# A change to a kernel

A Trainium2 kernel in raw Bass. Each change is traced through the code before it is run; then its result is given, and at the end why.

## The inputs

From the reference program:

~~~python
D_MODEL = 1024
BATCH = 1
SEQ = 256
DEPTH = 2
MEM_LEN = 256
HEAD_DIM = 64
EPS = 1e-6
A_WIDTH = D_MODEL // 2
A_HEADS = A_WIDTH // HEAD_DIM
MOBA_BLOCK = 256
MOBA_TOPK = 3
MOBA_QCHUNK = 64
B_HEADS = 4
B_VW = D_MODEL // 4
B_DV = B_VW // B_HEADS
B_DK = B_DV // 2
B_KW = B_HEADS * B_DK
GATE_RANK = 16
GATE_TEMP = 16.0
GLA_CHUNK = 64
M_WIDTH = D_MODEL // 4
M_HEADS = 4
M_DH = M_WIDTH // M_HEADS
IN_SPLITS = (A_WIDTH, A_WIDTH, A_WIDTH, A_WIDTH,
             B_KW, B_KW, B_VW, B_VW, GATE_RANK,
             M_WIDTH, M_WIDTH)
IN_PROJ = sum(IN_SPLITS)
CHUNK = 64
N_MIXERS = 2
D_FF = 256 * ((8 * D_MODEL // 3 + 255) // 256)
RMS_EPS = 1e-6
L2_EPS = 1e-6
SC_WIDTH = 3
GDN_HEAD_DIM = 128
GDN_K_HEADS = D_MODEL // 128
GDN_V_HEADS = 2 * GDN_K_HEADS
GDN_KEY_DIM = GDN_K_HEADS * GDN_HEAD_DIM
GDN_VAL_DIM = GDN_V_HEADS * GDN_HEAD_DIM
GDN_CONV_WIDTH = 4
GDN_CONV_DIM = 2 * GDN_KEY_DIM + GDN_VAL_DIM
GDN_IN_DIM = GDN_CONV_DIM + GDN_VAL_DIM + 2 * GDN_V_HEADS
def setup_inputs(seed=0):
    out = dict(first_inputs(seed))
    for name, value in second_inputs(seed + 1).items():
        if name != "x":
            out[name + "_2"] = value
    return out
def setup_inputs(seed=0):
    import zlib
    import numpy as np
    out = dict(_drawn_inputs(seed))
    spreads = {}
    factors = {'g_q_moba': 8.0,
     'g_k_moba': 8.0,
     'b_gate_up': 2.892,
     'g_gla_out': 5.729,
     'g_mem': 8.0,
     'g_q_mem': 8.0,
     'g_k_mem': 8.0,
     'gdn_dt_bias_2': 64.0,
     'gdn_norm_w_2': 35.909,
     'gdn_a_log_2': 8.0}
    for name, (base, spread) in spreads.items():
        noise = np.random.default_rng([zlib.crc32(name.encode()), seed]).standard_normal(out[name].shape)
        drawn = base * np.exp(spread * noise) if base else spread * noise
        out[name] = __import__('jax').numpy.asarray(drawn.astype(out[name].dtype))
    for name, factor in factors.items():
        out[name] = (out[name] * factor).astype(out[name].dtype)
    return out
~~~

## The kernel

This version passes the check below. Parts that the changes do not touch are left out, as marked.

~~~python
import math
import numpy as np
import concourse.bass as bass
from concourse import mybir
from contextlib import ExitStack
F32 = mybir.dt.float32
F32R = mybir.dt.float32r
BF16 = mybir.dt.bfloat16
U8 = mybir.dt.uint8
ACT = mybir.ActivationFunctionType
ALU = mybir.AluOpType
AX = mybir.AxisListType
P = 128
T = 256
TT = T // P
# ... lines 16 to 18 left out
RING = 4
SLOT = 2048
LEAD = 2
class Chain:
    def __init__(self, eng, sem):
        self.eng, self.sem, self.n = eng, sem, 0
    def mark(self, ins):
        self.n += 1
        ins.then_inc(self.sem, 1)
    def sync(self):
        self.eng.wait_ge(self.sem, self.n)
# ... lines 30 to 34 left out
        self.sem, self.base = sem, base
    def __call__(self, n):
        return self.sem, self.base + n
class Net:
# ... lines 39 to 69 left out
        self.G = [self.ps(f"G{i}") for i in range(2)]
        self.M = [self.ps(f"M{i}") for i in range(2)]
# ... lines 72 to 93 left out
    def columns(self, ap, width=P, side=0):
        n, row = ap.shape[0], self.next_row[side]
        for at in range(0, P, width):
# ... lines 97 to 106 left out
    def sb(self, name, shape, dt=F32):
        t = self.ctx.enter_context(self.nc.sbuf_tensor(self.prefix + name, shape, dt))
        size = {BF16: 2, U8: 1}.get(dt, 4) * math.prod(shape[1:])
        if size % 64:
            self.ctx.enter_context(self.nc.sbuf_tensor(self.prefix + name + "_end", [P, 64 - size % 64], U8))
        return t
    def scratch_dram(self, name, shape):
        return self.nc.dram_tensor(name, shape, F32, kind="Internal").ap()
# ... lines 115 to 119 left out
        sem, base = self.shared[name]
# ... lines 121 to 124 left out
class Walk:
    def __init__(self, net, eng, chain_sem=None):
        self.net, self.eng, self.u = net, eng, 0
        self.chain = Chain(eng, chain_sem) if chain_sem is not None else None
    def load(self, dst_dims, src):
        u, net = self.u, self.net
# ... lines 131 to 133 left out
        for piece in range(2):
            if len(dst_dims) == 2:
                assert k % 2 == 0
                dst = net.raw[:, u % RING, piece * k * m // 2:(piece + 1) * k * m // 2]
                dst = dst.rearrange("p (k n) -> p k n", k=k // 2)
                part = src[:, piece * k // 2:(piece + 1) * k // 2, :]
            else:
                dst = net.raw[:, u % RING, 0:k * 2 * m].rearrange("p (k g n) -> p k g n", k=k, g=2)[:, :, piece, :]
                part = src[:, :, piece, :]
            self.eng.dma_start(dst, part).then_inc(net.raw_full[u % RING], 16)
        self.u += 1
    def split_hi(self, half=None, half_done=None):
        net, v, act = self.net, self.u, self.eng
# ... lines 147 to 154 left out
        ins = act.activation(net.w_hi[:, v % RING, part], net.raw[:, v % RING, part], ACT.Copy)
# ... lines 156 to 159 left out
    def split_lo(self, half=None, half_ready=None, half_done=None):
        net, v, dve = self.net, self.u, self.eng
# ... lines 162 to 170 left out
        ins = dve.tensor_tensor(net.w_lo[:, v % RING, part], net.raw[:, v % RING, part],
                                net.w_hi[:, v % RING, part].bitcast(F32), ALU.subtract)
# ... lines 173 to 177 left out
        net, pe = self.net, self.eng
# ... lines 179 to 189 left out
    def unit(self, x_hi, x_lo, k0, nk, width, banks, start, stop, pieces=1, quarter=None, ahead=0):
        net, u, pe = self.net, self.u + ahead, self.eng
# ... lines 192 to 205 left out
        net, u, pe = self.net, self.u, self.eng
# ... lines 207 to 221 left out
        net, pe = self.net, self.eng
# ... lines 223 to 231 left out
    def last_units(self, post, parts):
        net, pe = self.net, self.eng
        u = self.u
        for tt in range(TT):
            for n, (x_hi, x_lo, k0, ready) in enumerate(parts):
                if tt == 0:
                    pe.wait_ge(net.w_lo_ready, u + n + 1)
                    if ready is not None:
                        pe.wait_ge(*ready)
# ... lines 241 to 251 left out
class Pre:
    def __init__(self, net, name, g, before, x=None, x_hi=None, x_lo=None, root=True, direct=False):
        self.net, self.g = net, g
# ... lines 255 to 268 left out
        self.banks = [net.G[0], net.G[1], net.M[0], net.M[1]]
# ... lines 270 to 292 left out
        for k, at, tok, bank, g in self.columns(n):
# ... lines 294 to 297 left out
        for k, at, tok, bank, g in self.columns(n):
# ... lines 299 to 301 left out
    def kept_round(self, act, k, turned):
        act.activation(self.x_hi[:, k, :], turned[:, k, :], ACT.Copy, scale=self.g[:, k:k + 1]).then_inc(self.hi.sem, 1)
# ... lines 304 to 308 left out
    def round(self, w, n):
        w.eng.wait_ge(*self.gained(n + 1))
        w.eng.activation(self.part(self.x_hi, n), self.y(n), ACT.Copy).then_inc(self.hi.sem, 1)
# ... lines 312 to 314 left out
    def y(self, n):
        return self.net.tmp[:, n % 2, :].rearrange("p (k t) -> p k t", k=4)
    def gain(self, dve, n):
# ... lines 318 to 321 left out
        dve.tensor_tensor(self.y(n), self.banks[n][:, :].rearrange("p (k t) -> p k t", k=4),
                          self.g[:, 4 * h:4 * h + 4].unsqueeze(2).to_broadcast([P, 4, P]), ALU.mult)           .then_inc(self.gained.sem, 1)
# ... lines 324 to 336 left out
        act, net = w.eng, self.net
# ... lines 338 to 346 left out
class Post:
    def __init__(self, net, name, g_row, scale, brow_free):
        self.net, self.g_row, self.scale, self.brow_free = net, g_row, scale, brow_free
# ... lines 350 to 362 left out
        act, net = w.eng, self.net
# ... lines 364 to 369 left out
    def root(self, w, tt):
        act, net = w.eng, self.net
        act.wait_ge(*self.squared(2 * tt + 2))
        ss = net.post_ss[:, tt:tt + 1]
        w.chain(act.activation(ss, net.ss4[:, tt, 1:2], ACT.Copy, scale=1.0 / D, bias=EPS))
# ... lines 375 to 394 left out
    def weigh(self, dve, tt, c):
        net, bank = self.net, self.net.A[2 * tt + c][:, :]
        dve.wait_ge(*self.squared(2 * tt + c + 1))
        dve.scalar_tensor_tensor(out=bank, in0=bank, scalar=self.scale, in1=net.brow[:, c * 512:(c + 1) * 512],
                                 op0=ALU.mult, op1=ALU.mult).then_inc(self.scaled.sem, 1)
    def add(self, dve, tt):
        net = self.net
        dve.wait_ge(*self.r_ready(tt + 1))
        dve.wait_ge(*self.scaled(2 * tt + 2))
        for c in range(2):
            cols = net.x[:, tt, c * 512:(c + 1) * 512]
            dve.scalar_tensor_tensor(out=cols, in0=net.A[2 * tt + c][:, :], scalar=net.post_r[:, tt:tt + 1],
                                     in1=cols, op0=ALU.mult, op1=ALU.add).then_inc(self.x_ready.sem, 1)
# ... lines 408 to 431 left out
class Ffn:
    def __init__(self, net, name, w_gu, w_dn, pre_g, post_row, before, brow_free):
        self.net, self.w_gu, self.w_dn = net, w_gu, w_dn
        self.steps = w_dn.shape[0] // 256
        self.pre = Pre(net, name, pre_g, before)
        self.post = Post(net, name, post_row, 0.5, brow_free)
        self.x_ready = self.post.x_ready
# ... lines 439 to 445 stand in the diff
        self.h_hi = net.shared_sem("ffn_h_hi", self.steps)
        self.h_lo = net.shared_sem("ffn_h_lo", self.steps)
# ... lines 448 to 467 left out
    def sp(self, w):
        for unit in self.order:
            j = unit[1]
            if unit[0] == "g":
                kh = unit[2]
                src = self.w_gu[kh * 512:(kh + 1) * 512, :].rearrange("(k p) (g n) -> p k g n", p=P, g=2)
                w.load([4, 2, 256], src[:, :, :, j * 256:(j + 1) * 256])
            else:
                w.load([2, D], self.w_dn[j * 256:(j + 1) * 256, :].rearrange("(k p) n -> p k n", p=P))
    def banks(self, j):
        if j == 0:
            return self.net.A[0:2]
        return self.net.G if j % 2 else self.net.M
# ... lines 481 to 487 stand in the diff
            w.eng.wait_ge(*(self.hidden(j - 1) if j - 2 in self.by_blocks else self.h_lo(j - 1)))
        b0, b1 = self.banks(j)
        w.unit(net.x_hi, net.x_lo, 4 * kh, 4, 512, [[b0], [b1]], kh == 0, kh == 1)
    def turn(self, w, j):
        net, pe = self.net, w.eng
        if j in self.by_blocks:
# ... lines 494 to 496 left out
        for kk in range(2):
# ... lines 498 to 502 left out
        net = self.net
# ... lines 504 to 506 left out
        net, pe = self.net, w.eng
# ... lines 508 to 539 left out
    def move(self, w, j, half):
        act = w.eng
# ... lines 542 to 549 stand in the diff
                ins = act.activation(self.hT[32 * b:32 * b + 32, :, :, i, :].rearrange("p k t n -> p t k n"),
                                     self.hb[32 * i:32 * i + 32, :, :, b, :], ACT.Copy)
                if half == 0 or (i, b) != (3, 3):
                    w.chain.mark(ins)
                else:
                    ins.then_inc(self.h_moved.sem, 1)
    def hid_hi(self, w, j):
        act = w.eng
# ... lines 558 to 564 stand in the diff
        else:
            act.wait_ge(*self.h_turned(self.turns(j)))
            src = self.turn_bank(j)[:, :]
        act.activation(self.hT_hi[:, at:at + 2, :].rearrange("p k t -> p (k t)"), src, ACT.Copy).then_inc(self.h_hi.sem, 1)
    def act(self, w):
# ... lines 570 to 575 left out
        w.split_hi()
        act.wait_ge(*self.pre.r_ready(1))
# ... lines 578 to 591 stand in the diff
        self.post.act(w)
    def clamp(self, w, j):
        net, dve = self.net, w.eng
        dve.wait_ge(net.unit_used, self.unit_end["g", j, 1])
        for tt in range(TT):
            ins = dve.tensor_scalar(self.z[:, tt, :], self.banks(j)[tt][:, 0:256], net.r[:, tt:tt + 1], CLAMP,
                                    ALU.mult, ALU.max)
        ins.then_inc(self.clamped.sem, 1)
    def gate(self, w, j):
        net, dve = self.net, w.eng
        dve.wait_ge(*self.gated(j + 1))
        w.chain(dve.tensor_tensor(self.gs[:, :, :], self.z[:, :, :], self.e[:, :, :], ALU.mult))
        for tt in range(TT):
            ins = dve.scalar_tensor_tensor(out=self.h[:, tt, :], in0=self.banks(j)[tt][:, 256:512],
                                           scalar=net.r[:, tt:tt + 1], in1=self.gs[:, tt, :],
                                           op0=ALU.mult, op1=ALU.mult)
# ... lines 608 to 615 stand in the diff
        dve = w.eng
        dve.wait_ge(*self.h_hi(j + 1))
        at = 2 * (j % 2)
        src = self.hT[:, :, :, :, :].rearrange("p k t i n -> p (k t i n)") if j in self.by_blocks \
            else self.turn_bank(j)[:, :]
        dve.tensor_tensor(self.hT_lo[:, at:at + 2, :].rearrange("p k t -> p (k t)"), src,
                          self.hT_hi[:, at:at + 2, :].rearrange("p k t -> p (k t)").bitcast(F32),
                          ALU.subtract).then_inc(self.h_lo.sem, 1)
    def dve(self, w):
# ... lines 625 to 633 left out
        self.clamp(w, 0)
        w.split_lo()
# ... lines 636 to 648 stand in the diff
        self.post.dve(w)
HD = 64
HEADS_A, HEADS_M, HEADS_B = 8, 4, 4
# ... lines 652 to 825 left out
class Block:
    def __init__(self, net, name, l, dram, gain, before):
        self.net, self.l, self.x_before, self.name = net, l, (before[0] if l else None), name
# ... lines 829 to 835 left out
        self.before = before
# ... lines 837 to 839 left out
        self.steps = [tuple(x.split(":")) for x in (SECOND_ORDER if l else FIRST_ORDER)]
# ... lines 841 to 909 left out
        self.src = {"mk": (self.y["mem"][:, :, 0:256], 4), "qm": (self.y["m"][:, :, 0:256], 4),
                    "qa": (self.y["qa"][:, :, :], 8), "ka": (self.y["ka"][:, :, :], 8),
                    "gla": (self.cat[:, :, 512:768], 4)}
# ... lines 913 to 921 left out
    def pair(self, step):
# ... lines 923 to 934 left out
        net = self.net
# ... lines 936 to 942 left out
        for step in self.steps:
# ... lines 944 to 960 left out
    def pe(self, w):
        net, pe = self.net, w.eng
# ... lines 963 to 981 left out
        for step in self.steps:
# ... lines 983 to 1002 left out
            elif kind == "unit":
# ... lines 1004 to 1012 left out
                banks = [[net.A[i % 3]], [net.A[(i + 1) % 3]]]
                if c == "mem":
                    ready = self.mempre.groups.index((q // 2, h)) + 1 if self.prev is None else 4 * h + 4
                    pe.wait_ge(*self.mempre.lo(ready))
# ... lines 1017 to 1021 left out
            elif kind == "turn":
# ... lines 1023 to 1030 left out
                else:
                    src = self.src[y[0:2]][0]
# ... lines 1033 to 1093 left out
            elif kind == "scores":
                heads = [(use[1], take_g(use)) for use in self.pair(step)]
                if heads[0][0] < HEADS_A:
                    pair, qT, kT = heads[0][0] // 2, self.qaT, self.kaT
                    pe.wait_ge(*self.misc_free(self.misc_no(("turn", f"qa{pair // 2}")) + 1))
                    pe.wait_ge(*self.misc_free(self.misc_no(("turn", f"ka{pair // 2}")) + 1))
                    spans = [(0, P), (P, T)]
                else:
                    pe.wait_ge(*self.misc_free(self.misc_no(("turn", "qm")) + 1))
                    pair, qT, kT = (heads[0][0] - HEADS_A) // 2, self.qmT, self.kmT
# ... lines 1104 to 1167 left out
    def act(self, w):
        net, act = self.net, w.eng
        for step in self.steps:
# ... lines 1171 to 1183 left out
            elif kind == "keep" and self.prev is None:
# ... lines 1185 to 1187 left out
                act.activation(self.mempre.part(self.memT, n), bank, ACT.Copy).then_inc(net.mem_kept, 1)
# ... lines 1189 to 1191 left out
            elif kind == "xpre":
                if self.prev is None:
                    act.wait_ge(net.rows_turned, 2)
                    act.activation(net.cols[:, 0:2, :], net.A[2][:, 0:2 * P], ACT.Copy).then_inc(net.cols_ready, 1)
# ... lines 1196 to 1228 left out
            elif kind in ("turn", "z", "pturn", "cturn"):
# ... lines 1230 to 1249 left out
                else:
                    y = step[1]
                    dst = {"qa": self.qaT, "ka": self.kaT, "qm": self.qmT, "mk": self.kmT}[y[0:2]]
# ... lines 1253 to 1282 left out
            elif kind == "scores":
                for use in self.pair(step):
# ... lines 1285 to 1287 left out
                    for tt in range(TT):
                        if n < HEADS_A:
                            span = slice(0, P) if tt == 0 else slice(P, P + T)
                            src = self.Pb[:, i % 3, span]
                        else:
                            span = slice(tt * T, (tt + 1) * T)
                            src = net.G[self.g_no(use) % 2][:, span]
# ... lines 1295 to 1301 left out
        for step in self.steps:
# ... lines 1303 to 1306 left out
    def dve(self, w):
        net, dve = self.net, w.eng
        for step in self.steps:
# ... lines 1310 to 1335 left out
            elif kind == "norm1":
                y = step[1]
                i = self.norms.index(y)
                src, heads = self.src[y]
# ... lines 1340 to 1352 left out
            elif kind == "norm2":
                y = step[1]
                i = self.norms.index(y)
                src, heads = self.src[y]
# ... lines 1357 to 1364 left out
            elif step == ("turn", "rb"):
                m = self.misc_no(step)
                dve.wait_ge(*self.misc_done(m + 1))
                dve.tensor_copy(self.rbT[:, :], net.M[m % 2][0:RANK, 0:T]).then_inc(self.misc_free.sem, 1)
# ... lines 1369 to 1430 left out
            elif kind == "gfin":
# ... lines 1432 to 1437 left out
                dve.tensor_tensor(self.cat[:, :, 512:768], self.cat[:, :, 512:768],
                                  self.gate[:, :, 512:768], ALU.mult).then_inc(self.cat_part.sem, 1)
            elif kind == "scores":
                for use in self.pair(step):
# ... lines 1442 to 1446 left out
                    if n < HEADS_A:
                        logits = self.Pb[:, i % 3, 0:P + T]
                        slope = 2.0 ** (-8.0 * (n + 1) / HEADS_A)
                        w.chain(dve.scalar_tensor_tensor(out=logits, in0=net.neg_dist[:, :],
                                                         scalar=slope * HD ** 0.5, in1=bank[:, 0:P + T],
                                                         op0=ALU.mult, op1=ALU.add))
                        for tt, span in enumerate((slice(0, P), slice(P, P + T))):
                            w.chain.mark(dve.tensor_reduce(self.mx[:, i, tt:tt + 1], logits[:, span], AX.X, ALU.max))
                    else:
                        w.chain.mark(dve.tensor_reduce(self.mx[:, i, :],
                                                       bank[:, :].rearrange("p (t n) -> p t n", t=TT), AX.X, ALU.max))
                    w.chain.sync()
                    dve.tensor_scalar(self.nm[:, i, :], self.mx[:, i, :], -(HD ** -0.5), None, ALU.mult)\
                       .then_inc(self.maxed.sem, 1)
            elif kind == "join":
# ... lines 1462 to 1468 left out
                for tt in range(TT):
                    ins = dve.tensor_tensor(
                        self.cat[:, tt, at:at + 4 * HD].rearrange("p (h d) -> p h d", d=HD),
                        net.A[3][:, tt * T:(tt + 1) * T].rearrange("p (h d) -> p h d", d=HD),
                        self.rr[:, tt, i0:i0 + 4].unsqueeze(2).to_broadcast([P, 4, HD]), ALU.mult)
                    if tt == 0:
                        w.chain.mark(ins)
                ins.then_inc(self.o_free.sem, 1)
                dve.wait_ge(*self.o_free(g + 1))
            elif kind == "jgate":
# ... lines 1479 to 1482 left out
                dve.tensor_tensor(self.cat[:, :, at:at + 4 * HD], self.cat[:, :, at:at + 4 * HD],
                                  self.gate[:, :, at:at + 4 * HD], ALU.mult).then_inc(self.cat_part.sem, 1)
            elif kind == "cturn":
# ... lines 1486 to 1489 left out
                dve.tensor_tensor(self.catT_lo[g][:, at, :], net.M[m % 2][:, :],
                                  self.catT_hi[g][:, at, :].bitcast(F32), ALU.subtract)\
                   .then_inc(self.cat_lo.sem, 1)
            elif kind == "add":
                c = int(step[1])
                dve.wait_ge(net.unit_used, self.u_out + 3 + c)
                for tt in range(TT):
                    cols = net.x[:, tt, c * 512:(c + 1) * 512]
                    ins = dve.tensor_tensor(cols, net.A[2 * c + tt][:, :], cols, ALU.add)
                    if tt == 0:
                        w.chain.mark(ins)
                ins.then_inc(self.x_ready.sem, 1)
class Conv:
    def __init__(self, net, name, dram, gain, before, brow_free):
        self.net = net
# ... lines 1505 to 1509 left out
        self.x_ready = self.post.x_ready
        taps = dram["sc_conv_w_2"][0]
        self.width = taps.shape[0]
        self.taps = net.columns(taps.rearrange("j (k p) -> (j k) p", p=P))
        self.c_out, self.cv, self.b_out = s("c_out"), s("cv"), s("b_out")
        self.cv_turned, self.b_turned = s("cv_turned"), s("b_turned")
        self.tapped = s("tapped")
        self.y, self.y_hi_ready, self.y_lo_ready = s("y"), s("y_hi"), s("y_lo")
        self.u0 = len(net.sizes)
        net.sizes += [4 * 512] * 16
        self.post.end = self.u0 + 16
        steps = "unit:c:0:0 unit:c:0:1 c:0 unit:v:0:0 unit:v:0:1 cv:0 unit:b:0:0 turncv:0 unit:b:0:1 b:0 " \
                "unit:c:1:0 turnb:0 mul:0 unit:c:1:1 c:1 unit:v:1:0 unit:v:1:1 cv:1 unit:b:1:0 turncv:1 " \
                "unit:b:1:1 b:1 turnb:1 mul:1 out"
        self.steps = [tuple(x.split(":")) for x in steps.split()]
        self.chunks = [("c", 0), ("v", 0), ("b", 0), ("c", 1), ("v", 1), ("b", 1)]
    def tensors(self, net):
        self.c = net.sb("sc_c", [P, TT, 512])
        self.b = net.sb("sc_b", [P, TT, 512])
        self.cvs = net.sb("sc_cv", [P, TT, 512])
        self.t = net.sb("sc_t", [P, 4, T])
        self.y_hi = net.sb("sc_y_hi", [P, KT, T], F32R)
        self.y_lo = net.sb("sc_y_lo", [P, KT, T], F32R)
    def pool(self, pool):
        self.post.pool(pool)
    def sp(self, w):
        for what, half in self.chunks:
            at = {"b": 0, "c": D, "v": 2 * D}[what] + 512 * half
            for h in range(2):
                w.load([4, 512], self.w_in[512 * h:512 * h + 512, at:at + 512].rearrange("(k p) n -> p k n", p=P))
        for h in range(4):
            w.load([2, D], self.w_out[256 * h:256 * h + 256, :].rearrange("(k p) n -> p k n", p=P))
    def banks(self, n):
        A = self.net.A
        return (A[0], A[1]) if n % 2 == 0 else (A[2], A[3])
    def pe(self, w):
        net, pe = self.net, w.eng
        if not self.pre.joined:
            self.pre.pe(pe)
        for step in self.steps:
            kind = step[0]
            if kind == "unit":
                n = self.chunks.index((step[1], int(step[2])))
                h = int(step[3])
                if n == 0:
                    if h == 0:
                        w.first_units(self.pre, [[bank] for bank in self.banks(0)])
                    continue
                if n >= 2 and h == 0:
                    what, half = self.chunks[n - 2]
                    sem, per = {"c": (self.c_out, 1), "v": (self.cv, 1), "b": (self.b_out, 1)}[what]
                    pe.wait_ge(*sem(half + 1))
                b0, b1 = self.banks(n)
                w.unit(net.x_hi, net.x_lo, 4 * h, 4, 512, [[b0], [b1]], h == 0, h == 1)
            elif kind in ("turncv", "turnb"):
                half = int(step[1])
                src, banks, sem, ready = (self.cvs, net.G, self.cv_turned, self.cv) if kind == "turncv" \
                    else (self.b, net.M, self.b_turned, self.b_out)
                pe.wait_ge(*ready(half + 1))
                if half:
                    pe.wait_ge(*self.y(2))
                else:
                    pe.wait_ge(*self.pre.lo(4))
                for pair in range(2):
                    for kk in range(2):
                        for tt in range(TT):
                            k = 2 * pair + kk
                            mm = pe.transpose(banks[pair][:, kk * T + tt * P:kk * T + (tt + 1) * P],
                                              src[:, tt, k * P:(k + 1) * P], net.ident[:, :])
                    mm.then_inc(sem.sem, 1)
            elif kind == "out":
                pe.wait_ge(*self.cv(2))
                pe.wait_ge(*self.b_out(2))
# ... lines 1583 to 1586 left out
    def act(self, w):
        net, act = self.net, w.eng
        if not self.pre.joined:
            self.pre.act(w)
        for step in self.steps:
# ... lines 1592 to 1597 left out
            elif kind in ("c", "b"):
                half = int(step[1])
                n = self.chunks.index((kind, half))
                act.wait_ge(net.unit_used, self.u0 + 2 * (n + 1))
                if kind == "c" and half:
                    act.wait_ge(*self.cv(1))
                if kind == "b" and half:
                    act.wait_ge(*self.b_turned(2))
                for tt in range(TT):
                    ins = act.activation((self.c if kind == "c" else self.b)[:, tt, :],
                                         self.banks(n)[tt][:, :], ACT.Copy, scale=net.r[:, tt:tt + 1])
                ins.then_inc((self.c_out if kind == "c" else self.b_out).sem, 1)
            elif kind == "turncv":
                half = int(step[1])
                for pair in range(2):
                    act.wait_ge(*self.cv_turned(2 * half + pair + 1))
                    if half:
                        act.wait_ge(*self.y_lo_ready(pair + 1))
                    for kk in range(2):
                        k = 4 * half + 2 * pair + kk
                        at = (self.width - 1) * KT + k
                        ins = act.activation(self.t[:, 2 * pair + kk, :],
                                             net.G[pair][:, kk * T:(kk + 1) * T], ACT.Copy,
                                             scale=self.taps[:, at:at + 1])
                    ins.then_inc(self.tapped.sem, 1)
            elif kind == "mul":
                half = int(step[1])
                for pair in range(2):
                    n = 2 * half + pair
                    act.wait_ge(*self.y(n + 1))
                    act.activation(self.y_hi[:, 2 * n:2 * n + 2, :], self.t[:, 2 * pair:2 * pair + 2, :],
                                   ACT.Copy).then_inc(self.y_hi_ready.sem, 1)
# ... lines 1630 to 1633 left out
    def dve(self, w):
        net, dve = self.net, w.eng
        if not self.pre.joined:
            self.pre.dve(w)
        for step in self.steps:
            kind = step[0]
            if kind == "unit":
                w.split_lo()
            elif kind == "cv":
                half = int(step[1])
                n = self.chunks.index(("v", half))
                dve.wait_ge(net.unit_used, self.u0 + 2 * (n + 1))
                dve.wait_ge(*self.c_out(half + 1))
                if half:
                    dve.wait_ge(*self.cv_turned(2))
                for tt in range(TT):
                    ins = dve.scalar_tensor_tensor(out=self.cvs[:, tt, :], in0=self.banks(n)[tt][:, :],
                                                   scalar=net.r[:, tt:tt + 1], in1=self.c[:, tt, :],
                                                   op0=ALU.mult, op1=ALU.mult)
                    if tt == 0:
                        w.chain.mark(ins)
                ins.then_inc(self.cv.sem, 1)
            elif kind == "turncv":
                half = int(step[1])
                for pair in range(2):
                    dve.wait_ge(*self.tapped(2 * half + pair + 1))
                    for back in range(1, self.width):
                        for kk in range(2):
                            k = 4 * half + 2 * pair + kk
                            at = (self.width - 1 - back) * KT + k
                            row = self.t[:, 2 * pair + kk, back:T]
                            w.chain.mark(dve.scalar_tensor_tensor(
                                out=row, in0=net.G[pair][:, kk * T:(kk + 1) * T - back],
                                scalar=self.taps[:, at:at + 1], in1=row, op0=ALU.mult, op1=ALU.add))
                        w.chain.sync()
            elif kind == "mul":
                half = int(step[1])
                for pair in range(2):
                    n = 2 * half + pair
                    t = self.t[:, 2 * pair:2 * pair + 2, :].rearrange("p k t -> p (k t)")
                    dve.wait_ge(*self.b_turned(n + 1))
                    dve.tensor_tensor(t, t, net.M[pair][:, :], ALU.mult).then_inc(self.y.sem, 1)
                for pair in range(2):
                    n = 2 * half + pair
                    dve.wait_ge(*self.y_hi_ready(n + 1))
                    dve.tensor_tensor(self.y_lo[:, 2 * n:2 * n + 2, :], self.t[:, 2 * pair:2 * pair + 2, :],
                                      self.y_hi[:, 2 * n:2 * n + 2, :].bitcast(F32), ALU.subtract)\
# ... lines 1681 to 1811 left out
class Gdn:
    def __init__(self, net, name, dram, gain, before, brow_free):
        self.net, self.name = net, name
# ... lines 1815 to 1820 left out
        taps = dram["gdn_conv_w_2"][0]
        self.width, self.ctiles = taps.shape[0], taps.shape[1] // P
        self.taps = net.columns(taps.rearrange("j (k p) -> (j k) p", p=P), side=1)
# ... lines 1824 to 1858 left out
        self.steps = [tuple(x.split(":")) for x in GDN_ORDER]
# ... lines 1860 to 1868 left out
        if step[0] in ("qk", "ot"):
# ... lines 1870 to 1882 left out
        self.G, self.eG, self.neG = (net.sb(f"gd_{n}", [P, TT, GV]) for n in ("G", "eG", "neG"))
# ... lines 1884 to 1886 left out
        self.before = net.sb("gd_before", [P, P])
# ... lines 1888 to 1910 left out
    def pool(self, pool):
        net = self.net
        self.post.pool(pool)
        for dst, src in zip((self.a_row, self.dt_row), self.rows_dram):
            pool.dma_start(dst[:, :], src.partition_broadcast(P) if len(src.shape) == 1
                           else src[0].partition_broadcast(P)).then_inc(self.small_loaded.sem, 16)
# ... lines 1917 to 1932 left out
        for half in range(2):
# ... lines 1934 to 1952 left out
        for step in self.steps:
# ... lines 1954 to 1956 left out
        sem, per = {"pe": (self.c_pe, 11), "act": (self.c_act, 10), "dve": (self.c_dve, 6)}[engine]
# ... lines 1958 to 1962 left out
        for step in self.steps:
# ... lines 1964 to 2024 left out
        before = self.uses[b][:self.uses[b].index(step)]
# ... lines 2026 to 2043 left out
    def pe(self, w):
        net, pe = self.net, w.eng
# ... lines 2046 to 2048 left out
        for step in self.steps:
# ... lines 2050 to 2116 left out
            elif kind == "qk":
                bank = self.take(pe, step)
                pair = int(step[1])
                pe.wait_ge(*self.l2(self.norms.index(("norm", f"q{pair // 2}", str(pair % 2))) + 1))
# ... lines 2121 to 2168 left out
        net = self.net
# ... lines 2170 to 2254 left out
    def act(self, w):
        net, act = self.net, w.eng
        if not self.pre.joined:
            self.pre.act(w)
        for step in self.steps:
# ... lines 2260 to 2268 left out
            elif kind == "evac":
# ... lines 2270 to 2275 left out
                if c == "ba":
                    act.activation(self.baT, net.A[0][0:32, 0:T], ACT.Copy).then_inc(self.evacuated.sem, 2)
# ... lines 2278 to 2282 left out
            elif kind == "ba":
# ... lines 2284 to 2302 left out
                elif step[1] == "1":
                    bank = self.written(act, step)
                    act.activation(self.G[:, :, :], bank[:, 0:TT * GV].rearrange("p (t h) -> p t h", t=TT),
                                   ACT.Copy).then_inc(self.bank_act[self.half_of(step)].sem, 1)
                    act.wait_ge(*self.bank_act[self.half_of(step)](self.reads(step)))
                    w.chain(act.activation(self.eG[:, :, :], self.G[:, :, :], ACT.Exp))
                    act.activation(self.neG[:, :, :], self.eG[:, :, :], ACT.Copy, scale=-1.0).then_inc(sem.sem, 1)
                elif step[1] == "2":
                    bank = self.written(act, step)
                    act.activation(self.tail[:, :], bank[:, T:T + GV], ACT.Copy).then_inc(self.bank_act[self.half_of(step)].sem, 1)
# ... lines 2313 to 2389 left out
        net, act = self.net, w.eng
# ... lines 2391 to 2453 left out
    def dve(self, w):
        net, dve = self.net, w.eng
        if not self.pre.joined:
            self.pre.dve(w)
        for step in self.steps:
# ... lines 2459 to 2487 left out
            elif kind == "conv":
# ... lines 2489 to 2491 left out
                for back in range(1, self.width):
                    for kk in range(2):
                        at = (self.width - 1 - back) * self.ctiles + self.ctile(c) + 2 * part + kk
                        row = self.t[:, 2 * part + kk, back:T]
# ... lines 2496 to 2504 left out
            elif kind == "silu":
                n = self.silus.index(step[1:3])
                half = slice(2 * int(step[2]), 2 * int(step[2]) + 2)
                if step[3] == "0":
                    taps = ("conv",) + step[1:3]
                    dve.wait_ge(*self.bank_dve[int(step[2])](self.reads(taps)))
# ... lines 2511 to 2518 left out
            elif kind == "norm":
# ... lines 2520 to 2523 left out
                dst = (self.qT if c[0] == "q" else self.kT)[:, first:first + 2, :].rearrange("p k t -> p (k t)")
                dve.scalar_tensor_tensor(out=dst, in0=self.t[:, half, :].rearrange("p k t -> p (k t)"),
                                         scalar=P ** -0.5 if c[0] == "q" else 1.0,
                                         in1=self.sg[:, half, :].rearrange("p k t -> p (k t)"),
                                         op0=ALU.mult, op1=ALU.mult).then_inc(self.l2.sem, 1)
# ... lines 2529 to 2612 left out
        net, dve = self.net, w.eng
# ... lines 2614 to 2616 left out
        sem = self.c_dve[i]
# ... lines 2618 to 2665 left out
def program(nc, dram, out, only=None):
    with ExitStack() as ctx:
        net = Net(nc, ctx, dram)
        x_in, out_t = dram["x"][0].rearrange("(t p) d -> p t d", p=P), out[0].rearrange("(t p) d -> p t d", p=P)
        phases, before, brow_free = [], (net.x_in, 1, "columns"), None
# ... lines 2671 to 2703 left out
        net.late_loads = len(net.row_loads[0])
# ... lines 2705 to 2716 left out
        def _(pool):
# ... lines 2718 to 2725 left out
            for dst, src in net.row_loads[0]:
                pool.dma_start(dst, src).then_inc(net.params, 16)
# ... lines 2728 to 2762 left out
        def _(act):
# ... lines 2764 to 2766 left out
            for dst, src in net.row_loads[1]:
                act.dma_start(dst, src).then_inc(net.first_params, 16)
            act.wait_ge(net.rows_turned, 1)
            act.activation(net.cols[:, 2, :], net.M[1][:, 0:P], ACT.Copy).then_inc(net.cols_ready, 1)
# ... lines 2771 to 2781 left out
        def _(pe):
# ... lines 2783 to 2786 left out
            pe.transpose(net.M[1][:, 0:P], net.rows[:, 2, :], net.ident[:, :]).then_inc(net.rows_turned, 1)
# ... lines 2788 to 2793 left out
def kernel(**inputs):
# ... lines 2795 to 2798 left out
    for name in INPUTS:
        arrays[f"in_{name}"] = np.ascontiguousarray(inputs[name])
        dram[name] = nc.dram_tensor(f"in_{name}", arrays[f"in_{name}"].shape, F32, kind="ExternalInput").ap()
# ... lines 2802 to 2804 left out
~~~

## The check

Each version is built for the chip and then run in the instruction-level simulator with its race detector on. The run must end, and the outputs must be finite and agree with the reference within bounds. A version can fail by a data race, a semaphore race, a deadlock, NaN or inf, wrong values, a read of memory that it has not written, or a refusal by the build. The simulator fills memory that was never written with NaN and refuses most reads of bytes that still belong to an earlier tile.

## Change 1, to the kernel above

~~~diff
--- before.py
+++ after.py
@@ -439,7 +439,7 @@
         self.clamped = net.shared_sem("ffn_gate", self.steps)
         self.gated = net.shared_sem("ffn_sigmoid", self.steps)
         self.hidden = net.shared_sem("ffn_hidden", self.steps)
-        self.by_blocks = range(1, self.steps - 2)
+        self.by_blocks = range(0, self.steps - 2)
         self.h_turned = net.shared_sem("ffn_h_turned", self.steps - len(self.by_blocks))
         self.h_blocks = net.shared_sem("ffn_h_blocks", len(self.by_blocks))
         self.h_moved = net.shared_sem("ffn_h_moved", len(self.by_blocks))
@@ -481,7 +481,7 @@
     def turn_bank(self, j):
         return self.net.M[0] if j == 0 else self.banks(j)[0]
     def turns(self, j):
-        return j + 1 if j == 0 else j + 1 - len(self.by_blocks)
+        return j + 1 - len(self.by_blocks)
     def gate_up(self, w, j, kh):
         net = self.net
         if kh == 0 and j >= 2:
@@ -542,8 +542,8 @@
         if j not in self.by_blocks:
             return
         if half == 0:
-            act.wait_ge(*self.h_blocks(j))
-            if j > 1:
+            act.wait_ge(*self.h_blocks(j + 1))
+            if j > 0:
                 act.wait_ge(*self.h_lo(j))
         for i in (2 * half, 2 * half + 1):
             for b in range(4):
@@ -558,7 +558,7 @@
         at = 2 * (j % 2)
         if j in self.by_blocks:
             w.chain.sync()
-            act.wait_ge(*self.h_moved(j))
+            act.wait_ge(*self.h_moved(j + 1))
             if j >= 2:
                 act.wait_ge(self.net.unit_used, self.unit_end["d", j - 2])
             src = self.hT[:, :, :, :, :].rearrange("p k t i n -> p (k t i n)")
@@ -578,14 +578,11 @@
         self.sigmoid(w, 0)
         for j in range(1, self.steps):
             w.split_hi()
-            if j == 1:
-                self.hid_hi(w, 0)
             self.move(w, j - 1, 0)
             if j < self.steps - 1:
                 w.split_hi()
             self.move(w, j - 1, 1)
-            if j > 1:
-                self.hid_hi(w, j - 1)
+            self.hid_hi(w, j - 1)
             self.sigmoid(w, j)
             w.split_hi()
         self.hid_hi(w, self.steps - 1)
@@ -608,8 +605,8 @@
         ins.then_inc(self.hidden.sem, 1)
         if j in self.by_blocks:
             dve.wait_ge(*self.hidden(j + 1))
-            if j > 1:
-                dve.wait_ge(*self.h_moved(j - 1))
+            if j > 0:
+                dve.wait_ge(*self.h_moved(j))
             dve.transpose(self.hb[:, :, :, :, :].rearrange("p t k b n -> p (t k b n)"),
                           self.h[:, :, :].rearrange("p t c -> p (t c)")).then_inc(self.h_blocks.sem, 1)
     def hid_lo(self, w, j):
@@ -636,13 +633,10 @@
         self.gate(w, 0)
         for j in range(1, self.steps):
             w.split_lo()
-            if j == 1:
-                self.hid_lo(w, 0)
             self.clamp(w, j)
             if j < self.steps - 1:
                 w.split_lo()
-            if j > 1:
-                self.hid_lo(w, j - 1)
+            self.hid_lo(w, j - 1)
             self.gate(w, j)
             w.split_lo()
         self.hid_lo(w, self.steps - 1)
~~~

### Trace

**Step 1. The hunks.**
- `by_blocks` goes from `range(1, steps - 2)` to `range(0, steps - 2)`. It sizes the semaphores `h_turned`, `h_blocks` and `h_moved`, and is tested by `gate_up`, `turn`, `move`, `hid_hi`, `gate` and `hid_lo`.
- `turns(j)` loses its case for j = 0.
- `move` waits `h_blocks(j + 1)`, and `h_lo(j)` from j > 0. Buffers: `hb`, `hT`.
- `hid_hi` waits `h_moved(j + 1)`.
- The `act` loop: `hid_hi(0)` moves behind the second `split_hi` and both moves.
- `gate` waits `h_moved(j)` from j > 0 before the transpose into `hb`.
- The `dve` loop: `hid_lo(0)` moves behind `clamp(1)` and the second `split_lo`.

**Step 2. Counts.** D_FF = 256 * ((2730 + 255) // 256) = 256 * 11 = 2816, so `steps` = 11. `by_blocks` becomes 0..8, nine entries, and `h_turned` is sized 11 - 9 = 2. The PE-turned steps are j = 9 and 10, giving `turns(9)` = 1 and `turns(10)` = 2, which fit the size. `h_blocks` and `h_moved` get one increment per block step: j = 0 gives 1, j = 4 gives 5, j = 8 gives 9. The waits read `h_blocks(1)`, `h_blocks(5)`, `h_blocks(9)`, and the same for `h_moved`. Nine increments match a size of 9, so the next user's base of a shared semaphore is right.

**Step 3. Does `gate(0)` make the blocks safely?** `ins.then_inc(self.hidden.sem, 1)` is followed by `dve.wait_ge(*self.hidden(1))`. It covers the second write of `h`. The first write is earlier in VectorE's strict FIFO, on the same engine. The transpose then reads all of `h` and increments `h_blocks` to 1. The Trainium skill's VectorE page says the DRAIN is no visibility fence for a same-engine read; here a semaphore wait stands between, as for later j. At j = 0 no wait on `h_moved` is made, and no move of this Ffn has read `hb`. A previous Ffn's last move precedes its `hid_hi(8)`, through `w.chain.sync()` and `h_moved`, and `hid_lo(8)` waited for that. Its `hb` is free.

**Step 4. `h` overwritten by `gate(1)`.** Is the transpose of step 0 done reading? `self.hid_lo(w, j - 1)` stands before `self.gate(w, j)`; for j = 1 it waits `h_hi(1)`, which follows `h_moved(1)`, which follows `h_blocks(1)`. The read is complete. `gate(1)` then waits `h_moved(1)` before overwriting `hb`. The last of the sixteen activations carries that increment, and ScalarE is strict FIFO; the other fifteen are also behind `w.chain.sync()`, which `hid_hi(0)` passes before `h_hi(1)`. That closes the write after read on `hb` too.

**Step 5. `hT`.** `move(0, 0)` writes i = 0, 1 and `move(0, 1)` writes i = 2, 3, each with b = 0..3, so all four 32-partition groups and all four i are filled. Nothing is left as NaN. `hid_hi(0)` syncs the chain and waits `h_moved(1)`, then reads `hT`. `hid_lo(0)` waits `h_hi(1)` and reads the same; VectorE is behind ScalarE's moves by that chain. `move(1, 0)` waits `h_blocks(2)` and, since 1 > 0, `h_lo(1)`. That is `hid_lo(0)`, so the overwrite is ordered. A middle trip, j = 4: `h_blocks(5)`, `h_lo(4)`, then `hid_hi(4)` with `h_moved(5)` and `unit_end["d", 2]`. The last trip, j = 8: `h_blocks(9)`, `h_lo(8)`, `h_moved(9)`. `move(9, .)` returns and `hid_hi(9)` waits `h_turned(1)`.

**Step 6. `hT_hi` and `hT_lo` slot 0.** `hid_hi(0)` used to wait on a PE transpose. Now it follows `hidden(1)`, then `clamp(0)`, then `unit_used` at `unit_end["g", 0, 1]`. The Trainium skill says matmuls complete in program order, so every PE reader of an earlier phase is finished. j = 2 writes slot 0 again behind `unit_end["d", 0]`. This stays ordered.

**Step 7. PSUM.** `gate_up(2, 0)` writes M and formerly waited `h_lo(1)`, because step 0 was turned into `M[0]`. Now 0 is in `by_blocks` and it waits `hidden(1)`. Who else still reads M? Step 0's gate and up are in `A[0:2]`, and the transposed block no longer touches `M[0]`. The readers left are those of `Pre`, which feed `x_hi`/`x_lo`; the units of step 0 consumed all of these before `clamp(0)` could run. `gate_up(3, 0)` writes G behind `hidden(2)`, unchanged. `gate_up(10, 0)` writes M behind `hidden(9)`, after `gate(8)` read it. `d0` writes the A banks and must come after `gate(0)` has read `A[0:2]`: `h_lo(1)` implies `h_hi(1)`, `h_moved(1)`, `h_blocks(1)`, `hidden(1)`. The down body is left out; its operands need `h_lo(1)` in any case.

**Step 8. `turn(0)` on the PE.** The printed head is `if j in self.by_blocks:` and the body is left out. For j = 0 this branch is now taken. Any special case for 0 elsewhere in PE code cannot be seen.

**Step 9. Deadlock at j = 1.** ScalarE: split, `move(0, 0)`, split, `move(0, 1)`, `hid_hi(0)`, `sigmoid(1)`. VectorE: split, `clamp(1)`, split, `hid_lo(0)`, `gate(1)`, split. `move(0, 0)` needs `gate(0)`, which stands before VectorE's loop and needs only `sigmoid(0)`. The printed splits are 27 for j = 1..9, 2 for j = 10 and 1 before the loop; 33 units (22 + 11) leave three for the left-out lines, and likely four units are split before the loop. The splits at j = 1 would be then units 5, 6 and 7. With `RING = 4`, the two before `hid_hi(0)` would reuse the slots of units 1 and 2, both of step 0's gate half, so neither needs `d0`.

**Step 10. Could `clamp(1)` wait on `d0`?** `clamp(1)` waits `unit_end["g", 1, 1]`, and now precedes `hid_lo(0)`. A PE order with `d0` before `g 1 1` would close a cycle: `d0` needs `h_lo(1)`, behind `clamp(1)`. `self.order` is left out. For j >= 2 the kernel already ran `clamp(j)` before `hid_lo(j - 1)`, so there `d(j-1)` follows `g j 1`. With that order for j = 1 as well, `d0` follows `g 1 1`, which is unit 4, already split before the loop. At j = 2 the second split is unit 9, reusing slot of unit 5 = `g 2 0`, whose `hidden(1)` came before the loop. No cycle appears under that order, though the order itself rests on unprinted lines.

**Step 11. Operands.** The transpose, the 32-partition copies and the subtract are the same instructions on the same buffers as for j = 1; values are the same product, moved exactly, so rounding into `hT_hi`/`hT_lo` is unchanged.

**Step 12. Weighing.** Counts, buffer reuse and bank reuse all close on printed lines. The riskiest new access is ScalarE's write of `hT` at step 1 after step 0, closed by `if j > 0: act.wait_ge(*self.h_lo(j))`. The residual risk is a stall, should the unprinted order place `d0` before `g 1 1`, or an unprinted special case for j = 0. The forecast is a pass.

Verdict before the run: it passes the check (chance of passing: 84 in 100).

### Result

The version passed the check. It also gave the right result on a Trainium2 chip.

## Why change 1 passed

A near version read memory that it had not written, or went out of bounds:

~~~text
RuntimeError: Attempt to read data for sbuf tensor ffn00_ffn_hT (id: 110) accessed memory that's potentially conflicting with
  - block1_y_mem (line 108, 
~~~

From that version to this one (the hunks that bear on the fault; 12 others are left out):

~~~diff
--- before.py
+++ after.py
@@ -543,6 +543,6 @@
             return
         if half == 0:
-            act.wait_ge(*self.h_blocks(j))
-            if j > 1:
+            act.wait_ge(*self.h_blocks(j + 1))
+            if j > 0:
                 act.wait_ge(*self.h_lo(j))
         for i in (2 * half, 2 * half + 1):
@@ -559,5 +559,5 @@
         if j in self.by_blocks:
             w.chain.sync()
-            act.wait_ge(*self.h_moved(j))
+            act.wait_ge(*self.h_moved(j + 1))
             if j >= 2:
                 act.wait_ge(self.net.unit_used, self.unit_end["d", j - 2])
@@ -579,12 +579,9 @@
         for j in range(1, self.steps):
             w.split_hi()
-            if j == 1:
-                self.hid_hi(w, 0)
             self.move(w, j - 1, 0)
             if j < self.steps - 1:
                 w.split_hi()
             self.move(w, j - 1, 1)
-            if j > 1:
-                self.hid_hi(w, j - 1)
+            self.hid_hi(w, j - 1)
             self.sigmoid(w, j)
             w.split_hi()
~~~

Once `by_blocks` starts at 0, step 0's hidden tile passes through `hb` and `hT`, so `hid_hi(0)` must follow both moves and wait for step 0's own counts. In the passing loop `self.hid_hi(w, j - 1)` stands after `self.move(w, j - 1, 1)`. `hid_hi` runs `w.chain.sync()` for the fifteen marked copies and waits `h_moved(j + 1)`, which is 1 for j = 0. `move(0, 0)` waits `h_blocks(1)`.

The near version's range is not among the printed hunks, but the faulting read of `hT` implies that it was already the wider one. It kept `if j == 1: self.hid_hi(w, 0)` ahead of `self.move(w, 0, 0)`, and its wait was `h_moved(j)`, that is `h_moved(0)`, which no increment of this phase has to meet. `hid_hi(0)` therefore read `hT` before step 0's copies wrote it. The message names a read of `ffn00_ffn_hT` over bytes conflicting with `block1_y_mem`; the reader is likely this activation, since `hid_lo(0)` waits `h_hi(1)` behind it. Its `move(0, 0)` also waited only `h_blocks(0)`, so moving the call alone would leave the read of `hb` unordered (not run). The rule comes from the code and message: a count wait for step j's own data must need step j's increment, and the write must be issued first.

The trace in hindsight. The forecast was right. Step 5 decided it: both moves fill `hT`, then chain and `h_moved(1)` precede the read; steps 2 to 4 close the counts, `h` and `hb`. Recounted: 11 steps, nine block steps, two PE turns, fifteen marks plus one `h_moved`, and 27 + 2 + 1 = 30 printed splits of 33. Step 3 weighed only an earlier Ffn as user of `hb`; the message shows that `hT` can share bytes with a Block tensor, which no step considered. Steps 8, 9 and 10 rested on the left-out body of `turn`, loop heads and `self.order`. The pass settles that the unprinted order gives no stall here and that no left-out special case for j = 0 breaks the check.

To carry over. When a range of steps routed through a buffer is extended down to 0, check that each count wait for step j's own data becomes j + 1, so that step 0 does not wait on 0, and that any special-cased call for step 0 is issued after the writes that it now reads.
